# A change to a kernel

A Trainium2 kernel in Tile. Each change is traced through the code before it is run; then its result is given, and at the end why.

## The inputs

From the reference program:

~~~python
D_MODEL = 1024
BATCH = 1
SEQ = 4096
DEPTH = 1
DEC_BATCH = 1
DEC_SEQ = 32
PAST_LEN = 1024
CHUNK = 64
D_CONV = 512
CONV_A_WIDTH = 3
N_HEADS_GDN = 4
HEAD_DIM = 128
D_GDN = N_HEADS_GDN * HEAD_DIM
D_QKV = 3 * D_GDN
CONV_QKV_WIDTH = 4
D_MIX = D_CONV + D_GDN
PROJ_SIZES = (D_CONV, D_CONV, D_CONV, D_CONV, D_QKV, D_GDN, N_HEADS_GDN, N_HEADS_GDN)
D_PROJ = 4 * D_CONV + D_QKV + D_GDN + 2 * N_HEADS_GDN
RMS_EPS = 1e-6
L2_EPS = 1e-6
kernel_name = "hybrid_shortconv_gated_deltanet_stream_step"
_drawn_inputs = setup_inputs
def setup_inputs(seed: int = 0) -> dict:
    key = jax.random.key(seed)
    ks = jax.random.split(key, 16)
    f32 = jnp.float32
    x_prompt = jax.random.normal(ks[0], (BATCH, SEQ, D_MODEL), f32)
    x_sample = jax.random.normal(ks[1], (DEC_BATCH, DEC_SEQ, D_MODEL), f32)
    cache_conv_a = jax.random.normal(ks[2], (DEPTH, DEC_BATCH, CONV_A_WIDTH - 1, D_CONV), f32)
    cache_conv_qkv = jax.random.normal(ks[3], (DEPTH, DEC_BATCH, CONV_QKV_WIDTH - 1, D_QKV), f32)
    state_gdn = 0.1 * jax.random.normal(ks[4], (DEPTH, DEC_BATCH, N_HEADS_GDN, HEAD_DIM, HEAD_DIM), f32)
    ln_pre = 1.0 + 0.01 * jax.random.normal(ks[5], (DEPTH, D_MODEL), f32)
    w_in = jax.random.normal(ks[6], (DEPTH, D_MODEL, D_PROJ), f32) * D_MODEL ** -0.5
    conv_a_w = jax.random.normal(ks[7], (DEPTH, CONV_A_WIDTH, D_CONV), f32) * CONV_A_WIDTH ** -0.5
    conv_qkv_w = jax.random.normal(ks[8], (DEPTH, CONV_QKV_WIDTH, D_QKV), f32) * CONV_QKV_WIDTH ** -0.5
    a_log = jnp.log(jax.random.uniform(ks[9], (DEPTH, N_HEADS_GDN), f32, 1.0, 16.0))
    dt_bias = 0.1 * jax.random.normal(ks[10], (DEPTH, N_HEADS_GDN), f32)
    gdn_norm_w = 1.0 + 0.01 * jax.random.normal(ks[11], (DEPTH, HEAD_DIM), f32)
    w_out = jax.random.normal(ks[12], (DEPTH, D_MIX, D_MODEL), f32) * D_MIX ** -0.5
    ln_post = 1.0 + 0.01 * jax.random.normal(ks[13], (DEPTH, D_MODEL), f32)
    return {"x_prompt": x_prompt, "x_sample": x_sample,
            "cache_conv_a": cache_conv_a, "cache_conv_qkv": cache_conv_qkv, "state_gdn": state_gdn,
            "ln_pre": ln_pre, "w_in": w_in, "conv_a_w": conv_a_w, "conv_qkv_w": conv_qkv_w,
            "a_log": a_log, "dt_bias": dt_bias, "gdn_norm_w": gdn_norm_w,
            "w_out": w_out, "ln_post": ln_post}
def setup_inputs(seed=0):
    import zlib
    import numpy as np
    out = dict(_drawn_inputs(seed))
    spreads = {}
    factors = {'state_gdn': 25.52,
     'ln_pre': 3.383,
     'dt_bias': 4.901,
     'gdn_norm_w': 64.0,
     'ln_post': 42.063,
     'cache_conv_a': 4.179,
     'cache_conv_qkv': 3.889}
    for name, (base, spread) in spreads.items():
        noise = np.random.default_rng([zlib.crc32(name.encode()), seed]).standard_normal(out[name].shape)
        drawn = base * np.exp(spread * noise) if base else spread * noise
        out[name] = __import__('jax').numpy.asarray(drawn.astype(out[name].dtype))
    for name, factor in factors.items():
        out[name] = (out[name] * factor).astype(out[name].dtype)
    return out
~~~

## The kernel

This version passes the check below.

~~~python
import math
from contextlib import ExitStack
import concourse.bass as bass
import concourse.tile as tile
from concourse import mybir
from concourse._compat import with_exitstack
from concourse.masks import make_identity
F16 = mybir.dt.float16
BF16 = mybir.dt.bfloat16
F32 = mybir.dt.float32
I32 = mybir.dt.int32
AF = mybir.ActivationFunctionType
ALU = mybir.AluOpType
PSUM = bass.MemoryType.PSUM
DRAM = bass.MemoryType.DRAM
P = 128
D = 1024
KT = D // P
NH = 4
NB1 = 256
NB2 = 512
EPS = 1e-6
HS = 10
WS = 14
EXP_MASK = 0x7F800000
BIT = 1 << 23
def bc(ap, axis, n):
    shape = list(ap.shape)
    shape.insert(axis, n)
    return ap.unsqueeze(axis).to_broadcast(shape)
@with_exitstack
def hybrid_kernel(
    ctx: ExitStack,
    tc: tile.TileContext,
    x_prompt, x_sample, cache_conv_a, cache_conv_qkv, state_gdn, ln_pre, w_in,
    conv_a_w, conv_qkv_w, a_log, dt_bias, gdn_norm_w, w_out, ln_post,
    y_prompt, y_sample, nca_p, ncq_p, ngd_p, nca_s, ncq_s, ngd_s,
):
    nc = tc.nc
    V, G, A, T = nc.vector, nc.gpsimd, nc.scalar, nc.tensor
    SEQ = x_prompt.shape[1]
    NS = x_sample.shape[1]
    dma = nc.sync.dma_start
    x_p, x_s = x_prompt[0], x_sample[0]
    w_in, w_out = w_in[0], w_out[0]
    cp = ctx.enter_context(tc.tile_pool(name="cp", bufs=1))
    wp = ctx.enter_context(tc.tile_pool(name="wp", bufs=1))
    dp = ctx.enter_context(tc.tile_pool(name="dp", bufs=1, space=DRAM))
    def const(shape, dtype, name):
        return cp.tile(shape, dtype, tag=name, name=name)
    ident = const([P, P], F32, "ident")
    make_identity(nc, ident)
    tri = const([P, P], BF16, "tri")
    G.memset(tri, 1.0)
    G.affine_select(out=tri, in_=tri, pattern=[[1, P]], compare_op=ALU.is_ge, fill=0.0,
                    base=0, channel_multiplier=-1)
    rev = const([P, P], BF16, "rev")
    V.tensor_scalar(rev, tri, -1.0, 1.0, ALU.mult, ALU.add)
    hm = const([P, 1], F32, "hm")
    V.memset(hm[0:64], 1.0)
    V.memset(hm[64:128], 0.0)
    ctr = const([P, P + 1], BF16, "ctr")
    V.tensor_scalar(ctr[:, 0:P], tri, hm, None, ALU.subtract)
    V.tensor_scalar(ctr[:, P:P + 1], hm, -1.0, None, ALU.mult)
    ctr_s = const([NS, NS + 1], BF16, "ctrs")
    V.memset(ctr_s, 0.0)
    V.tensor_copy(ctr_s[:, 0:NS], tri[0:NS, 0:NS])
    ones16 = const([P, P], BF16, "ones16")
    V.memset(ones16, 1.0)
    one1 = const([1, 1], F32, "one1")
    V.memset(one1, 1.0)
    mneg = const([P, P], F32, "mneg")
    G.memset(mneg, 0.0)
    G.affine_select(out=mneg, in_=mneg, pattern=[[1, P]], compare_op=ALU.is_ge, fill=-1e4,
                    base=0, channel_multiplier=-1)
    lnp = const([P, KT], F32, "lnp")
    dma(lnp, ln_pre[0].rearrange("(k p) -> p k", p=P))
    nea = const([P, NH], F32, "nea")
    dma(nea, a_log[0:1, :].to_broadcast([P, NH]))
    A.activation(nea, nea, AF.Exp)
    V.tensor_scalar(nea, nea, -1.0, None, ALU.mult)
    dtb = const([P, NH], F32, "dtb")
    dma(dtb, dt_bias[0:1, :].to_broadcast([P, NH]))
    gwc = const([P, 1], F32, "gwc")
    dma(gwc, gdn_norm_w[0].rearrange("(p o) -> p o", o=1))
    usc = const([P, 32], F32, "usc")
    ug = const([P, 8], F32, "ug")
    cw = const([P, 4, 12], F32, "cw")
    ca = const([P, 3, 4], F32, "ca")
    def rsqrt(x, y, t):
        V.tensor_scalar(t.bitcast(I32), x.bitcast(I32), 1, None, ALU.logical_shift_right)
        V.tensor_scalar(y.bitcast(I32), t.bitcast(I32), -1, float(0x5F3759DF), ALU.mult, ALU.add)
        for _ in range(3):
            V.tensor_tensor(t, y, y, ALU.mult)
            V.scalar_tensor_tensor(t, t, -0.5, x, ALU.mult, ALU.mult)
            V.scalar_tensor_tensor(y, t, 1.5, y, ALU.add, ALU.mult)
    NB2P = SEQ // NB2
    hTd = [dp.tile([P, 2, KT, NB2], F16, tag=f"hTd{i}", name=f"hTd{i}") for i in range(NB2P)]
    hTd_s = dp.tile([P, 2, KT, NS], F16, tag="hTds", name="hTds")
    mgd = [dp.tile([P, NH, NB2], F32, tag=f"mgd{i}", name=f"mgd{i}") for i in range(NB2P)]
    mgd_s = dp.tile([P, NH, NS], F32, tag="mgds", name="mgds")
    wad = [dp.tile([P, 2, KT, P], F16, tag=f"wad{i}", name=f"wad{i}") for i in range(16)]
    blocks1 = [dict(s=1, n=NS, o=0, C=NS, first=True, last=True, id="s")]
    for i in range(SEQ // NB1):
        blocks1.append(dict(s=0, n=NB1, o=i * NB1, C=P, first=i == 0, last=i == SEQ // NB1 - 1, id=str(i)))
    blocks2 = [dict(s=1, n=NS, o=0, first=True, last=True, id="s")]
    for i in range(NB2P):
        blocks2.append(dict(s=0, n=NB2, o=i * NB2, first=i == 0, last=i == NB2P - 1, id=str(i)))
    def w_tile(slot, ct):
        hi = wp.tile([P, KT, P], F16, tag=f"wh{slot}", name=f"wh_{ct}")
        lo = wp.tile([P, KT, P], F16, tag=f"wl{slot}", name=f"wl_{ct}")
        return hi, lo
    W = {}
    wg = wp.tile([P, KT, 16], F16, tag="wg", name="wg")
    pp = ctx.enter_context(tc.tile_pool(name="pp", bufs=2, space=PSUM))
    def bank(tag, shape, nm):
        return pp.tile(shape, F32, tag=tag, bufs=1 if tag in "om" else 2, name=f"{tag}{nm}")
    early = ExitStack()
    late = ExitStack()
    pl = late.enter_context(tc.tile_pool(name="pl", bufs=1, side="right"))
    pe = early.enter_context(tc.tile_pool(name="pe", bufs=1, side="left"))
    def te(shape, dtype, tag, bufs=1, nm=""):
        return pe.tile(shape, dtype, tag=tag, bufs=bufs, name=f"{tag}{nm}")
    def tl(shape, dtype, tag, bufs=1, nm=""):
        return pl.tile(shape, dtype, tag=tag, bufs=bufs, name=f"{tag}{nm}")
    def prep(ct, hi, lo, c0, n, uout=None, urow_out=None):
        w = te([P, D], F32, "xt", 3, f"w{ct}").rearrange("p (k c) -> p k c", k=KT)[:, :, :n]
        dma(w, w_in[:, c0:c0 + n].rearrange("(k p) c -> p k c", p=P))
        V.tensor_tensor(w, w, bc(lnp, 2, n), ALU.mult)
        ab = te([P, D], BF16, "jb", 1, f"w{ct}").rearrange("p (k c) -> p k c", k=KT)[:, :, :n]
        A.activation(ab, w, AF.Abs)
        L = bank("g", [P, P], f"L{ct}")[:, :n]
        for k in range(KT):
            T.matmul(L, ones16, ab[:, k, :], start=k == 0, stop=k == KT - 1)
        e = te([P, P], I32, "we", 1, f"_{ct}")[:, :n]
        V.tensor_scalar(e.bitcast(F32), L, 2.0 ** -100, None, ALU.max)
        V.tensor_scalar(e, e, EXP_MASK, None, ALU.bitwise_and)
        s = te([P, P], I32, "wsc", 1, f"_{ct}")[:, :n]
        V.tensor_scalar(s, e, -1, float((254 + WS) * BIT), ALU.mult, ALU.add)
        V.tensor_tensor(w, w, bc(s.bitcast(F32), 1, KT), ALU.mult)
        A.activation(hi, w, AF.Copy)
        G.tensor_tensor(lo, w, hi, ALU.subtract)
        if urow_out is not None:
            V.tensor_scalar(urow_out.bitcast(I32), e, 1, float(-(WS + HS) * BIT), ALU.mult, ALU.add)
        else:
            u = te([1, P], I32, "wu", 1, f"_{ct}")
            V.tensor_scalar(u, e[0:1, :], 1, float(-(WS + HS) * BIT), ALU.mult, ALU.add)
            up = bank("g", [P, 1], f"u{ct}")
            T.matmul(up, u.bitcast(F32), one1, start=True, stop=True)
            V.tensor_copy(uout, up)
    order = {"exp": None, "silu": None}
    def queued(kind, fn):
        other = order["silu" if kind == "exp" else "exp"]
        if other is not None:
            with tc.issue_after(other):
                i = fn()
        else:
            i = fn()
        order[kind] = getattr(i, "ins", i)
    def xprep(b):
        n = b["n"]
        sfx = "s" if b["s"] else ""
        hi = te([P, KT, NS if b["s"] else NB1], F16, "hhi" + sfx, 1 if b["s"] else 2, b["id"])
        lo = te([P, KT, NS if b["s"] else NB1], F16, "hlo" + sfx, 1 if b["s"] else 2, b["id"])
        src = x_s if b["s"] else x_p
        for t0 in range(0, n, P):
            m = min(P, n - t0)
            nm = f"{b['id']}_{t0}"
            xt = te([P, D], F32, "xt", 3, nm)
            dma(xt[:m], src[b["o"] + t0:b["o"] + t0 + m, :])
            jb = te([P, D], BF16, "jb", 1, nm)
            ss = te([P, 3], F32, "xss", 2, nm)[:m]
            A.activation(jb[:m], xt[:m], AF.Square, accum_out=ss[:, 0:1])
            V.tensor_scalar(ss[:, 0:1], ss[:, 0:1], 2.0 ** (-2 * HS) / D, EPS * 2.0 ** (-2 * HS), ALU.mult, ALU.add)
            rsqrt(ss[:, 0:1], ss[:, 1:2], ss[:, 2:3])
            A.activation(xt[:m], xt[:m], AF.Copy, scale=ss[:, 1:2])
            for q in range(2):
                tp = bank("g", [P, 4, P], f"x{nm}_{q}")
                for k in range(4):
                    T.transpose(tp[:, k, :m], xt[:m, (4 * q + k) * P:(4 * q + k + 1) * P], ident[:m, :m])
                A.activation(hi[:, 4 * q:4 * q + 4, t0:t0 + m], tp[:, :, :m], AF.Copy)
                V.tensor_tensor(lo[:, 4 * q:4 * q + 4, t0:t0 + m], tp[:, :, :m],
                                hi[:, 4 * q:4 * q + 4, t0:t0 + m], ALU.subtract)
        if b["s"]:
            dma(hTd_s[:, 0], hi)
            dma(hTd_s[:, 1], lo)
        else:
            dst, o = hTd[b["o"] // NB2], b["o"] % NB2
            dma(dst[:, 0, :, o:o + n], hi)
            dma(dst[:, 1, :, o:o + n], lo)
        b["hi"], b["lo"] = hi, lo
    def gates(b):
        C = b["C"]
        nch = b["nch"] = b["n"] // C
        nr = nch * NH
        hi, lo = b["hi"], b["lo"]
        nm = b["id"]
        def small(shape, tag, dtype=F32, bufs=2):
            return (tl if tag in ("E3", "bl", "bls") else te)(shape, dtype, tag, bufs, nm)
        gp = bank("g", [P, 2, 16], f"gate{nm}")[:C, :nch]
        for c in range(nch):
            for k in range(KT):
                T.matmul(gp[:, c, :], hi[:, k, c * C:(c + 1) * C], wg[:, k, :], start=k == 0, stop=False)
            for k in range(KT):
                T.matmul(gp[:, c, 0:8], lo[:, k, c * C:(c + 1) * C], wg[:, k, 0:8], start=False, stop=k == KT - 1)
        g16 = small([P, 2, 16], "g16")[:C, :nch]
        V.tensor_copy(g16, gp)
        z = small([P, 2, 8], "gz")[:C, :nch]
        V.tensor_tensor(z, g16[:, :, 0:8], g16[:, :, 8:16], ALU.add)
        V.tensor_tensor(z, z, bc(ug[:C], 1, nch), ALU.mult)
        V.tensor_tensor(z[:, :, 0:4], z[:, :, 0:4], bc(dtb[:C], 1, nch), ALU.add)
        ex = small([P, 2, 8], "gex")[:C, :nch]
        V.scalar_tensor_tensor(ex[:, :, 0:4], z[:, :, 0:4], -1.0, z[:, :, 0:4], ALU.mult, ALU.min)
        V.tensor_scalar(ex[:, :, 4:8], z[:, :, 4:8], -1.0, None, ALU.mult)
        queued("exp", lambda: A.activation(ex, ex, AF.Exp))
        u = small([P, 2, 8], "gu")[:C, :nch]
        V.tensor_scalar(u, ex, 1.0, None, ALU.add)
        sp = small([P, 2, 4], "gsp")[:C, :nch]
        queued("exp", lambda: A.activation(sp, u[:, :, 0:4], AF.Ln))
        ru = small([P, 2, 8], "ru")[:C, :nch]
        V.reciprocal(ru, u)
        beta = small([P, 2, NH], "beta")[:C, :nch]
        V.tensor_copy(beta, ru[:, :, 4:8])
        V.scalar_tensor_tensor(u[:, :, 0:4], u[:, :, 0:4], 1.0, ex[:, :, 0:4], ALU.subtract, ALU.subtract)
        V.tensor_tensor(u[:, :, 0:4], u[:, :, 0:4], ru[:, :, 0:4], ALU.mult)
        V.tensor_tensor(sp, sp, u[:, :, 0:4], ALU.subtract)
        V.scalar_tensor_tensor(sp, z[:, :, 0:4], 0.0, sp, ALU.max, ALU.add)
        V.tensor_tensor(sp, sp, bc(nea[:C], 1, nch), ALU.mult)
        spf = sp.rearrange("p c h -> p (c h)")
        g3 = small([P, 3, 8], "g3", BF16)[:C, :, :nr]
        V.tensor_copy(g3[:, 0], spf)
        V.tensor_tensor(spf, spf, g3[:, 0], ALU.subtract)
        V.tensor_copy(g3[:, 1], spf)
        V.tensor_tensor(g3[:, 2], spf, g3[:, 1], ALU.subtract)
        cm = ctr if C == P else ctr_s
        cs = bank("g", [P, 512], f"cs{nm}")
        pc = cs[:C, 0:9 * nr].rearrange("p (t a e) -> p t a e", t=3, a=3)
        for t, m in enumerate((rev[:C, :C], tri[:C, :C], cm[:C, :C])):
            T.matmul(pc[:, t], m, g3, start=True, stop=True)
        prow = cs[:nr, 128:128 + C + 1]
        for a in range(3):
            T.matmul(prow, g3[:, a, :], cm[:C, :C + 1], start=a == 0, stop=a == 2)
        T.transpose(cs[:nr, 288:288 + C], beta.rearrange("p c h -> p (c h)"), ident[:C, :C])
        E3 = small([P, 4, 8], "E3", bufs=3)[:, :, :nr]
        V.tensor_reduce(E3[:C, 1:4], pc.rearrange("p t a e -> p t e a"), axis=mybir.AxisListType.X, op=ALU.add)
        row = small([8, P + 1], "row", bufs=1)[:nr, :C + 1]
        V.tensor_copy(row, prow)
        brow = small([8, P], "brow", bufs=1)[:nr, :C]
        V.tensor_copy(brow, cs[:nr, 288:288 + C])
        nb = C // 32
        gd = dp.tile([8, P + 1], F32, tag="gd", bufs=2, name=f"gd{nm}")[:nr, :C + 1]
        dma(gd, row)
        bd = dp.tile([8, P], F32, tag="bd", bufs=2, name=f"bd{nm}")[:nr, :C]
        dma(bd, brow)
        sfx = "s" if b["s"] else ""
        bl = small([P, 32], "bl" + sfx, bufs=1)
        if nr * nb < 32:
            V.memset(bl, 0.0)
        for g in range(4):
            dma(bl[32 * g:32 * g + nr * nb], bd.rearrange("r (b i) -> r b i", i=32))
        b["bl"] = bl
        b["gd"], b["E3"] = gd, E3
        E3v = E3.rearrange("p t (c h) -> p t c h", h=NH)
        b["egl"], b["ed"], b["e1"], b["beta"] = E3v[:, 0], E3v[:C, 1], E3v[:C, 2], beta
    def decays(b):
        C, nch, E3 = b["C"], b["nch"], b["E3"]
        nr = nch * NH
        sfx = "s" if b["s"] else ""
        gB = te([P, nr, C + 1], F32, "gB" + sfx, 1, b["id"])
        dma(gB, b["gd"].unsqueeze(0).to_broadcast([P, nr, C + 1]))
        V.tensor_tensor(E3[:, 0], gB[:, :, C - 1], gB[:, :, C], ALU.subtract)
        def exps():
            if C < P:
                A.activation(E3[:, 0], E3[:, 0], AF.Exp)
                return A.activation(E3[:C, 1:3], E3[:C, 1:3], AF.Exp)
            return A.activation(E3[:, 0:3], E3[:, 0:3], AF.Exp)
        queued("exp", exps)
        E = gB[:C, :, :C]
        for c in range(nch):
            for i in range(c * NH, (c + 1) * NH):
                V.scalar_tensor_tensor(E[:, i], E[:, i], E3[:C, 3, i:i + 1], mneg[:C, :C], ALU.subtract, ALU.min)
            queued("exp", lambda: A.activation(E[:, c * NH:(c + 1) * NH], E[:, c * NH:(c + 1) * NH], AF.Exp))
        b["E"] = E
    def proj(b, cts, nm):
        n = b["n"]
        pt = bank("pj", [P, 2, NB1], f"{b['id']}_{nm}")
        for i, ct in enumerate(cts):
            wh, wl = W[ct]
            for k in range(KT):
                T.matmul(pt[:, i, :n], wh[:, k, :], b["hi"][:, k, :n], start=k == 0, stop=False)
                T.matmul(pt[:, i, :n], wh[:, k, :], b["lo"][:, k, :n], start=False, stop=False)
                T.matmul(pt[:, i, :n], wl[:, k, :], b["hi"][:, k, :n], start=False, stop=k == KT - 1)
        return pt
    def qkv_pair(b, c0, dst):
        n = b["n"]
        pt = proj(b, (16 + c0, 17 + c0), f"c{c0}")
        u = te([P, 2, 3 + NB1], F32, "u", 2, f"{b['id']}_{c0}")
        V.tensor_copy(u[:, :, 0:3], b["hist"][:, c0:c0 + 2, :])
        A.activation(u[:, :, 3:3 + n], pt[:, :, :n], AF.Copy)
        V.tensor_copy(b["hist_new"][:, c0:c0 + 2, :], u[:, :, n:n + 3])
        for i in range(2):
            d = dst[:, i]
            V.tensor_scalar(d, u[:, i, 0:n], cw[:, 0, c0 + i:c0 + i + 1], None, ALU.mult)
            for j in range(1, 4):
                V.scalar_tensor_tensor(d, u[:, i, j:j + n], cw[:, j, c0 + i:c0 + i + 1], d, ALU.mult, ALU.add)
        queued("silu", lambda: A.activation(dst, dst, AF.Silu))
    def z_pair(b, c0):
        n = b["n"]
        pt = proj(b, (28 + c0, 29 + c0), f"z{c0}")
        for i in range(2):
            queued("silu", lambda: A.activation(b["zg"][:, c0 + i, :n], pt[:, i, :n], AF.Silu,
                                                scale=usc[:, 28 + c0 + i:29 + c0 + i]))
    def stage1(b, c):
        C = b["C"]
        qk = b["qk"]
        sl = slice(c * C, (c + 1) * C)
        ss = b["ss"]
        nm = f"{b['id']}_{c}"
        jk = te([P, P], BF16, "jk", 2, nm)
        for x in range(2):
            tp = bank("g", [P, NH, P], f"t{x}{nm}")
            for h in range(NH):
                T.transpose(tp[:C, h, :], qk[:, h, x, sl], ident)
            for h in range(NH):
                A.activation(jk[:C], tp[:C, h, :], AF.Square, accum_out=ss[:, c, x, h:h + 1])
            if x == 0:
                kd = tl([P, NH, P], F32, "kd", 4, nm)[:C]
                V.tensor_tensor(kd, tp[:C], bc(b["ed"][:, c], 2, P), ALU.mult)
                b["kd"].append(kd)
        M = tl([P, NH, P], F32, "M", 4, nm)[:C, :, :C]
        at = tl([P, NH, P], F32, "at", 4, nm)[:C]
        E = b["E"][:, c * NH:(c + 1) * NH]
        for g in range(2):
            gq = bank("g", [P, 2, 2, P], f"q{g}{nm}")[:C, :, :, :C]
            for h in range(2):
                T.matmul(gq[:, h], qk[:, 2 * g + h, 0, sl], qk[:, 2 * g + h, :, sl], start=True, stop=True)
            V.tensor_tensor(M[:, 2 * g:2 * g + 2], gq[:, :, 0], E[:, 2 * g:2 * g + 2], ALU.mult)
            V.tensor_tensor(at[:, 2 * g:2 * g + 2, :C], gq[:, :, 1], E[:, 2 * g:2 * g + 2], ALU.mult)
        b["M"].append(M)
        b["at"].append(at)
        for q in range(C // 32):
            s = slice(32 * q, 32 * q + 32)
            dma(b["lad"][c, :, q].rearrange("h j i -> j h i"), M[s, :, s])
    def rnorms(b):
        C, nch = b["C"], b["nch"]
        r = te([P, 2, 2, NH], F32, "r", 2, b["id"])[:C, :nch]
        rf = r.rearrange("p c x h -> p (c x h)")
        rt = te([P, 2, 2, NH], F32, "rt", 2, b["id"])[:C, :nch].rearrange("p c x h -> p (c x h)")
        sf = b["ss"].rearrange("p c x h -> p (c x h)")
        V.tensor_scalar(sf, sf, EPS, None, ALU.add)
        rsqrt(sf, rf, rt)
        sm = tl([P, 5, 2, NH], F32, "sm", 3, b["id"])[:C, :, :nch]
        rk, rq = r[:, :, 0], r[:, :, 1]
        br, nb_, nbe, cc, c2 = (sm[:, i] for i in range(5))
        V.tensor_tensor(br, b["beta"], rk, ALU.mult)
        V.scalar_tensor_tensor(nb_, br, -1.0, rk, ALU.mult, ALU.mult)
        V.tensor_tensor(nbe, nb_, b["e1"], ALU.mult)
        V.tensor_scalar(cc, rq, P ** -0.5, None, ALU.mult)
        V.scalar_tensor_tensor(c2, cc, 1.0 / P, cc, ALU.mult, ALU.mult)
        b.update(br=br, nb_=nb_, nbe=nbe, cc=cc, c2=c2)
    def subst(b):
        nb = b["C"] // 32
        nl = b["nch"] * NH * nb
        la = tl([P, 32, 32], F32, "la", 1, b["id"])
        lt = tl([P, 32, 8], F32, "lt", 1, b["id"])
        if nl < 32:
            G.memset(la, 0.0)
        for g in range(4):
            dma(la[32 * g:32 * g + nl], b["lad"].rearrange("c h q j i -> (c h q) j i"))
        rl = tl([P, 32], F32, "rl", 1, b["id"])
        V.tensor_scalar(rl, la.rearrange("p a b -> p (a b)")[:, ::33], EPS, None, ALU.add)
        V.reciprocal(rl, rl)
        V.tensor_tensor(rl, rl, b["bl"], ALU.mult)
        G.memset(lt, 0.0)
        for g in range(4):
            G.memset(lt.rearrange("p a b -> p (a b)")[32 * g:32 * g + 32, 64 * g:64 * g + 64:9], 1.0)
        G.tensor_tensor(la, la, bc(rl, 1, 32), ALU.mult)
        for j in range(31):
            r, w = 31 - j, min(j + 1, 8)
            tm = tl([P, 192], F32, "ltm", 1, f"{b['id']}_{j}")[:, :r * w].rearrange("p (r w) -> p r w", w=w)
            G.tensor_tensor(tm, bc(la[:, j, j + 1:32], 2, w), bc(lt[:, j, 0:w], 1, r), ALU.mult)
            G.tensor_tensor(lt[:, j + 1:32, 0:w], lt[:, j + 1:32, 0:w], tm, ALU.subtract)
        ltd = dp.tile([4, 32, 256], F32, tag="ltd", bufs=2, name=f"ltd{b['id']}")
        dma(ltd.rearrange("g l f -> (g l) f"), lt.rearrange("p a b -> p (a b)"))
        b["Tc"] = []
        for c in range(b["nch"]):
            tcl = te([P, NH, 32], F32, "Tcs", 1, "s") if b["s"] else tl([P, NH, 32], F32, "Tc", 2, f"{b['id']}_{c}")
            tcl = tcl[:b["C"]]
            src = ltd[:, c * NH * nb:(c + 1) * NH * nb].rearrange("g (h q) f -> g h (q f)", q=nb)
            src = src.rearrange("g h (p e) -> p h g e", e=8)
            for h in range(NH):
                dma(tcl[:, h].rearrange("p (g e) -> p g e", e=8), src[:, h])
            b["Tc"].append(tcl)
    NU = 2
    Us = [tl([P, NH, P], F32, f"U{i}") for i in range(NU)]
    for u in Us:
        G.memset(u, 0.0)
    ucount = [0]
    def merge(b, c):
        C = b["C"]
        nb = C // 32
        Tc, M, nb_ = b["Tc"][c], b["M"][c], b["nb_"]
        U = Us[ucount[0] % NU]
        ucount[0] += 1
        b["U"].append(U)
        for q in range(nb):
            s = slice(32 * q, 32 * q + 32)
            V.transpose(U[s, :, s], Tc[s])
        if nb == 1:
            return
        nm = f"{b['id']}_{c}"
        X = tl([P, NH, 32], F32, "X", 1, nm)
        pm = bank("m", [P, 512], nm)
        px = pm[:, 0:128].rearrange("p (h e) -> p h e", h=NH)
        pu = pm[:, 128:256].rearrange("p (h e) -> p h e", h=NH)
        pt = pm[0:64, 256:512].rearrange("p (h e) -> p h e", h=NH)
        py = pm[:, 0:256].rearrange("p (h e) -> p h e", h=NH)
        pv = pt
        for q in (0, 2):
            s0, s1 = slice(32 * q, 32 * q + 32), slice(32 * q + 32, 32 * q + 64)
            for h in range(NH):
                T.matmul(px[s1, h], M[s0, h, s1], Tc[s0, h], start=True, stop=True)
            V.tensor_tensor(X[s1], px[s1], bc(nb_[s1, c], 2, 32), ALU.mult)
        for q in (0, 2):
            s0, s1 = slice(32 * q, 32 * q + 32), slice(32 * q + 32, 32 * q + 64)
            for h in range(NH):
                T.matmul(pu[s0, h], X[s1, h], U[s1, h, s1], start=True, stop=True)
            A.activation(U[s0, :, s1], pu[s0], AF.Copy)
        for h in range(NH):
            T.transpose(pt[:, h], U[0:64, h, 0:64], ident[:64, :64])
        Y = tl([P, NH, 64], F32, "Y", 1, nm)
        T1 = Y[0:64]
        A.activation(T1, pt, AF.Copy)
        for h in range(NH):
            T.matmul(py[64:128, h], M[0:64, h, 64:128], T1[:, h], start=True, stop=True)
        V.tensor_tensor(Y[64:128], py[64:128], bc(nb_[64:128, c], 2, 64), ALU.mult)
        for h in range(NH):
            T.matmul(pv[:, h], Y[64:128, h], U[64:128, h, 64:128], start=True, stop=True)
        A.activation(U[0:64, :, 64:128], pv, AF.Copy)
    state = {}
    def rec_a(b, c):
        C = b["C"]
        nm = f"{b['id']}_{c}"
        sl = slice(c * C, (c + 1) * C)
        qk, v, U, kd = b["qk"], b["v"], b["U"][c], b["kd"][c]
        S = state[b["s"]]
        vt = bank("r", [P, NH, P], f"t{nm}")[:C]
        for h in range(NH):
            T.transpose(vt[:, h], v[:, h, sl], ident)
        R = tl([P, NH, P], F32, "R", 2, nm)[:C]
        for h in range(NH):
            A.activation(R[:, h], vt[:, h], AF.Copy, scale=b["br"][:, c, h:h + 1])
        pk = bank("r", [P, NH, P], f"k{nm}")[:C]
        for h in range(NH):
            T.matmul(pk[:, h], qk[:, h, 0, sl], S[:, h], start=True, stop=True)
        for h in range(NH):
            V.scalar_tensor_tensor(R[:, h], pk[:, h], b["nbe"][:, c, h:h + 1], R[:, h], ALU.mult, ALU.add)
        pq = bank("r", [P, NH, P], f"q{nm}")[:C]
        for h in range(NH):
            T.matmul(pq[:, h], qk[:, h, 1, sl], S[:, h], start=True, stop=True)
        o = tl([P, NH, P], F32, "o", 2, nm)[:C]
        for h in range(NH):
            A.activation(o[:, h], pq[:, h], AF.Copy, scale=b["e1"][:, c, h:h + 1])
        pv = bank("r", [P, NH, P], f"v{nm}")[:C]
        for h in range(NH):
            T.matmul(pv[:, h], U[:C, h, :C], R[:, h], start=True, stop=True)
        vn = tl([P, NH, P], F32, "vn", 1, nm)[:C]
        A.activation(vn, pv, AF.Copy)
        pS = bank("r", [P, NH, P], f"S{nm}")
        for h in range(NH):
            T.matmul(pS[:, h], kd[:, h], vn[:, h], start=True, stop=True)
        Sn = tl([P, NH, P], F32, "S", 3, nm)
        for h in range(NH):
            V.scalar_tensor_tensor(Sn[:, h], S[:, h], b["egl"][:, c, h:h + 1], pS[:, h], ALU.mult, ALU.add)
        state[b["s"]] = Sn
        b["rec"] = (o, vn)
    def rec_b(b, c):
        C = b["C"]
        nm = f"{b['id']}_{c}"
        sl = slice(c * C, (c + 1) * C)
        o, vn = b["rec"]
        po = bank("o", [P, NH, P], f"o{nm}")[:C]
        for h in range(NH):
            T.matmul(po[:, h], b["at"][c][:, h, :C], vn[:, h], start=True, stop=True)
        V.tensor_tensor(o, o, po, ALU.add)
        so = tl([P, 3, NH], F32, "so", 2, nm)[:C]
        jk = b["at"][c]
        for h in range(NH):
            A.activation(jk[:, h], o[:, h], AF.Square, accum_out=so[:, 0, h:h + 1])
        f = so[:, 1]
        V.tensor_tensor(so[:, 0], so[:, 0], b["c2"][:, c], ALU.mult)
        V.tensor_scalar(so[:, 0], so[:, 0], EPS, None, ALU.add)
        rsqrt(so[:, 0], f, so[:, 2])
        V.tensor_tensor(f, f, b["cc"][:, c], ALU.mult)
        V.tensor_tensor(o, o, bc(f, 2, P), ALU.mult)
        pm = bank("o", [P, NH, P], f"m{nm}")[:, :, :C]
        for h in range(NH):
            T.transpose(pm[:, h], o[:, h], ident[:C, :C])
        mg = b["zg"][:, :, sl]
        V.scalar_tensor_tensor(mg, pm, gwc, mg, ALU.mult, ALU.mult)
        if b["s"]:
            dma(mgd_s, mg)
        else:
            o0 = b["o"] + c * C
            dma(mgd[o0 // NB2][:, :, o0 % NB2:o0 % NB2 + C], mg)
    def setup_block(b):
        b["nch"] = b["n"] // b["C"]
        b["qk"] = tl([P, NH, 2, NB1], F32, "qk", 3, b["id"])
        b["v"] = tl([P, NH, NB1], F32, "v", 2, b["id"])
        b["zg"] = tl([P, NH, NB1], F32, "zg", 2, b["id"])
        b["hist_new"] = te([P, 12, 3], F32, "hist", 4, b["id"])
        b["ss"] = te([P, 2, 2, NH], F32, "ss", 2, b["id"])[:b["C"], :b["nch"]]
        nb = b["C"] // 32
        b["lad"] = dp.tile([2, NH, 4, 32, 32], F32, tag=f"lad{nb}", bufs=2, name=f"lad{b['id']}")[:b["nch"], :, :nb]
        b["kd"], b["M"], b["at"], b["U"] = [], [], [], []
    def prep_b(ct):
        W[ct] = w_tile(ct - 16, ct)
        prep(ct, W[ct][0], W[ct][1], ct * P, P, uout=usc[:, ct:ct + 1])
        if ct < 28:
            c = ct - 16
            V.tensor_tensor(cw[:, :, c], cw[:, :, c], usc[:, ct:ct + 1].to_broadcast([P, 4]), ALU.mult)
    wa_next = [0]
    def prep_a():
        ct = wa_next[0]
        if ct >= 16:
            return
        wa_next[0] += 1
        hl = te([P, D], F32, "xt", 3, f"wa{ct}").bitcast(F16).rearrange("p (x k c) -> p x k c", x=2, k=KT)
        prep(ct, hl[:, 0], hl[:, 1], ct * P, P, uout=usc[:, ct:ct + 1])
        dma(wad[ct], hl)
    def init_hist(b, ct):
        c = ct - 16
        inv = te([P, 1], I32, "inv", 2, f"{ct}")
        V.tensor_scalar(inv, usc[:, ct:ct + 1].bitcast(I32), -1, float(254 * BIT), ALU.mult, ALU.add)
        V.tensor_scalar(b["hist"][:, c], hq[:, :, c], inv.bitcast(F32), None, ALU.mult)
    def out_hist(b):
        ho = te([P, 3, 12], F32, "ho", 1, b["id"])
        V.tensor_tensor(ho.rearrange("p j c -> p c j"), b["hist_new"], bc(usc[:, 16:28], 2, 3), ALU.mult)
        hp = bank("g", [36, P], f"ho{b['id']}")
        T.transpose(hp, ho.rearrange("p j c -> p (j c)"), ident)
        hr = te([36, P], F32, "cst", 1, "hr" + b["id"])
        V.tensor_copy(hr, hp)
        dma((ncq_s if b["s"] else ncq_p)[0, 0].rearrange("j (c p) -> (j c) p", p=P), hr)
    def out_state(b):
        dma((ngd_s if b["s"] else ngd_p)[0, 0].rearrange("h k v -> k h v"), state[b["s"]])
    groups = [blocks1[0:2]] + [[b] for b in blocks1[2:]]
    smp = blocks1[0]
    xprep(smp)
    prep("g", wg[:, :, 0:8], wg[:, :, 8:16], 4096, 8, urow_out=ug)
    xprep(blocks1[1])
    cst = te([48, P], F32, "cst")
    dma(cst, conv_qkv_w[0].rearrange("j (c p) -> (j c) p", p=P))
    cps = bank("g", [P, 48], "cst")
    T.transpose(cps, cst, ident[:48, :48])
    V.tensor_copy(cw.rearrange("p j c -> p (j c)"), cps)
    cst2 = te([36, P], F32, "cst")
    dma(cst2, cache_conv_qkv[0, 0].rearrange("j (c p) -> (j c) p", p=P))
    cps2 = bank("g", [P, 36], "cst2")
    T.transpose(cps2, cst2, ident[:36, :36])
    hq = te([P, 3, 12], F32, "hq")
    V.tensor_copy(hq.rearrange("p j c -> p (j c)"), cps2)
    S0 = tl([P, NH, P], F32, "S", 3, "s0")
    dma(S0, state_gdn[0, 0].rearrange("h k v -> k h v"))
    state[1] = S0
    Z0 = tl([P, NH, P], F32, "S", 3, "z0")
    V.memset(Z0, 0.0)
    state[0] = Z0
    for b in groups[0]:
        gates(b)
        decays(b)
        b["hist"] = te([P, 12, 3], F32, "hist", 4, f"i{b['id']}")
    V.memset(blocks1[1]["hist"], 0.0)
    steps = [("k", 4), ("k", 6), ("q", 0), ("q", 2), ("v", 8), ("v", 10), ("z", 0), ("z", 2)]
    def finish(prevs, si):
        for p in prevs:
            n = p["nch"]
            if si == 0:
                merge(p, 0)
            elif si == 1:
                if n > 1:
                    merge(p, 1)
                rec_a(p, 0)
            elif si == 2:
                rec_b(p, 0)
                if n > 1:
                    rec_a(p, 1)
            elif si == 3:
                if n > 1:
                    rec_b(p, 1)
                if p["last"]:
                    out_state(p)
    prevs = []
    for gi, grp in enumerate(groups):
        for b in grp:
            setup_block(b)
            if gi:
                b["hist"] = groups[gi - 1][-1]["hist_new"]
        for si, (kind, c0) in enumerate(steps):
            if gi == 0:
                for c in (c0, c0 + 1):
                    ct = (28 if kind == "z" else 16) + c
                    prep_b(ct)
                    if kind != "z":
                        init_hist(smp, ct)
            for b in grp:
                n = b["n"]
                if kind == "z":
                    z_pair(b, c0)
                elif kind == "v":
                    qkv_pair(b, c0, b["v"][:, c0 - 8:c0 - 6, :n])
                else:
                    h0 = c0 % 4
                    qkv_pair(b, c0, b["qk"][:, h0:h0 + 2, 0 if kind == "k" else 1, :n])
            finish(prevs, si)
            if si == 2 and gi + 1 < len(groups):
                xprep(groups[gi + 1][0])
            if si in (4, 5):
                for b in grp:
                    if si - 4 < b["nch"]:
                        stage1(b, si - 4)
            if si == 5:
                for b in grp:
                    rnorms(b)
                    subst(b)
            if si == 3 and gi + 1 < len(groups):
                gates(groups[gi + 1][0])
            if si == 6 and gi >= 1 or si == 2 and gi == 4:
                prep_a()
        if gi + 1 < len(groups):
            decays(groups[gi + 1][0])
        for b in grp:
            if b["last"]:
                out_hist(b)
        prevs = grp
    while wa_next[0] < 16:
        prep_a()
    early.close()
    for si in range(4):
        finish(prevs, si)
    late.close()
    pe2 = ctx.enter_context(tc.tile_pool(name="pe2", bufs=1, side="left", reuse_waits="tile"))
    pl2 = ctx.enter_context(tc.tile_pool(name="pl2", bufs=1, side="right", reuse_waits="tile"))
    def t2(shape, dtype, tag, bufs=1, nm=""):
        return pe2.tile(shape, dtype, tag=tag, bufs=bufs, name=f"{tag}{nm}")
    def t3(shape, dtype, tag, bufs=1, nm=""):
        return pl2.tile(shape, dtype, tag=tag, bufs=bufs, name=f"{tag}{nm}")
    for a in range(4):
        for g in (2, 1, 0, 3):
            ct = 4 * g + a
            W[ct] = w_tile(ct, ct)
            dma(W[ct][0], wad[ct][:, 0])
            dma(W[ct][1], wad[ct][:, 1])
    csa = t2([12, P], F32, "csta")
    dma(csa, conv_a_w[0].rearrange("j (c p) -> (j c) p", p=P))
    cpa = bank("g", [P, 12], "cpa")
    T.transpose(cpa, csa, ident[:12, :12])
    uu = t2([P, 4], F32, "uu")
    V.tensor_tensor(uu, usc[:, 4:8], usc[:, 8:12], ALU.mult)
    inv = t2([P, 4], I32, "inva")
    V.tensor_scalar(inv, uu.bitcast(I32), -1, float(254 * BIT), ALU.mult, ALU.add)
    V.tensor_tensor(ca, cpa.rearrange("p (j c) -> p j c", c=4), bc(uu, 1, 3), ALU.mult)
    csa2 = t2([8, P], F32, "csta", 1, "2")
    dma(csa2, cache_conv_a[0, 0].rearrange("j (c p) -> (j c) p", p=P))
    cpa2 = bank("g", [P, 8], "cpa2")
    T.transpose(cpa2, csa2, ident[:8, :8])
    hsa = t2([P, 4, 2], F32, "hista", 4, "s")
    V.tensor_tensor(hsa.rearrange("p c j -> p j c"), cpa2.rearrange("p (j c) -> p j c", c=4),
                    bc(inv.bitcast(F32), 1, 2), ALU.mult)
    hza = t2([P, 4, 2], F32, "hista", 4, "z")
    V.memset(hza, 0.0)
    lnq = t3([P, D], F32, "lnq")
    woh = t3([P, KT, D], F16, "woh")
    wol = t3([P, KT, D], F16, "wol")
    rm = t3([P, KT], F32, "rm")
    def prep_out(m):
        w = t3([P, D], F32, "xr", 2, f"w{m}")
        dma(w, w_out[m * P:(m + 1) * P, :])
        jk = t3([P, D], F32, "y", 1, f"w{m}")
        L = t3([P, 1], F32, "woL", 2, f"{m}")
        A.activation(jk, w, AF.Abs, accum_out=L)
        e = t3([P, 2], I32, "woe", 2, f"{m}")
        V.tensor_scalar(L, L, 2.0 ** -100, None, ALU.max)
        V.tensor_scalar(e[:, 0:1], L.bitcast(I32), EXP_MASK, None, ALU.bitwise_and)
        V.tensor_scalar(e[:, 1:2], e[:, 0:1], -1, float((254 + WS) * BIT), ALU.mult, ALU.add)
        V.tensor_scalar(rm[:, m:m + 1].bitcast(I32), e[:, 0:1], 1, float(-WS * BIT), ALU.mult, ALU.add)
        V.tensor_scalar(w, w, e[:, 1:2].bitcast(F32), None, ALU.mult)
        A.activation(woh[:, m], w, AF.Copy)
        V.tensor_tensor(wol[:, m], w, woh[:, m], ALU.subtract)
    def a_start(b, i):
        n = b["n"]
        if b["s"]:
            hTs = t2([P, 2, KT, NB2], F16, "hT", 2, "s").rearrange("p x k n -> p (x k n)")
            b["hT"] = hTs[:, 0:2 * KT * NS].rearrange("p (x k n) -> p x k n", x=2, k=KT)
            dma(b["hT"], hTd_s)
            b["hist"] = hsa
        else:
            b["hT"] = t2([P, 2, KT, NB2], F16, "hT", 2, b["id"])
            dma(b["hT"], hTd[b["o"] // NB2])
            b["hist"] = hza if b["first"] else blocks2[i - 1]["hist_new"]
        b["hist_new"] = t2([P, 4, 2], F32, "hista", 4, b["id"])
        sfx = "s" if b["s"] else ""
        b["ma"] = []
        b["mg"] = None
    def a_tile(b, a):
        n = b["n"]
        hT = b["hT"]
        pts = []
        for g, tag in ((2, "pj"), (1, "pj"), (0, "g"), (3, "g")):
            pt = bank(tag, [P, NB2], f"a{b['id']}_{a}_{g}")[:, :n]
            wh, wl = W[4 * g + a]
            for k in range(KT):
                T.matmul(pt, wh[:, k], hT[:, 0, k, :n], start=k == 0, stop=False)
                T.matmul(pt, wh[:, k], hT[:, 1, k, :n], start=False, stop=False)
                T.matmul(pt, wl[:, k], hT[:, 0, k, :n], start=False, stop=k == KT - 1)
            pts.append(pt)
        pX, pC, pB, pZ = pts
        nm = f"{b['id']}_{a}"
        xs = t2([P, NB2], F32, "xs", 1, nm)[:, :n]
        A.activation(xs, pX, AF.Copy)
        cx = t2([P, 2 + NB2], F32, "cx", 1, nm)
        V.tensor_copy(cx[:, 0:2], b["hist"][:, a])
        V.tensor_tensor(cx[:, 2:2 + n], pC, xs, ALU.mult)
        V.tensor_copy(b["hist_new"][:, a], cx[:, n:n + 2])
        cv = xs
        V.tensor_scalar(cv, cx[:, 0:n], ca[:, 0, a:a + 1], None, ALU.mult)
        for j in (1, 2):
            V.scalar_tensor_tensor(cv, cx[:, j:j + n], ca[:, j, a:a + 1], cv, ALU.mult, ALU.add)
        V.scalar_tensor_tensor(cv, pB, usc[:, a:a + 1], cv, ALU.mult, ALU.mult)
        if b["s"]:
            y = t2([P, NS], F32, "mas", 4, nm)
        else:
            y = t2([P, NB2], F32, "ma", 5, nm)
        A.activation(y, pZ, AF.Silu, scale=usc[:, 12 + a:13 + a])
        V.tensor_tensor(y, cv, y, ALU.mult)
        b["ma"].append(y)
    def mix_pair(b):
        n = b["n"]
        if b["s"]:
            mg = t3([P, NH, NS], F32, "mgs", 1, "s")
            dma(mg, mgd_s)
        else:
            mg = t3([P, NH, NB2], F32, "mg", 1, b["id"])
            dma(mg, mgd[b["o"] // NB2])
        mix = b["ma"] + [mg[:, h] for h in range(NH)]
        ap_ = bank("r", [P, NB2], f"am{b['id']}")[:, :n]
        for i, m in enumerate((4, 5, 6, 7, 0, 1, 2, 3)):
            ab = t3([P, NB2], BF16, "mab", 2, f"{b['id']}_{m}")[:, :n]
            A.activation(ab, mix[m], AF.Abs, scale=rm[:, m:m + 1])
            T.matmul(ap_, ones16, ab, start=i == 0, stop=i == KT - 1)
        e = t3([P, NB2], I32, "me", 1, b["id"])[:, :n]
        V.tensor_scalar(e.bitcast(F32), ap_, 2.0 ** -100, None, ALU.max)
        V.tensor_scalar(e, e, EXP_MASK, None, ALU.bitwise_and)
        s = t3([P, NB2], I32, "msc", 1, b["id"])[:, :n]
        V.tensor_scalar(s, e, -1, float((254 + WS) * BIT), ALU.mult, ALU.add)
        V.tensor_scalar(e[0:1], e[0:1], 1, float(-WS * BIT), ALU.mult, ALU.add)
        nt = (n + P - 1) // P
        ip = bank("r", [P, 4], f"ip{b['id']}")
        for t in range(nt):
            m = min(P, n - t * P)
            T.matmul(ip[:m, t:t + 1], e[0:1].bitcast(F32)[:, t * P:t * P + m], one1, start=True, stop=True)
        iv = t3([P, 4], F32, "iv", 2, b["id"])
        V.tensor_copy(iv[:min(P, n), :nt], ip[:min(P, n), :nt])
        if b["s"]:
            mh, ml = (t3([P, KT, NS], F16, x, 1, "s") for x in ("mhs", "mls"))
        else:
            mh, ml = (t3([P, KT, NB2], F16, x, 1, b["id"]) for x in ("mh", "ml"))
        for m in range(KT):
            V.scalar_tensor_tensor(mix[m], mix[m], rm[:, m:m + 1], s.bitcast(F32), ALU.mult, ALU.mult)
            A.activation(mh[:, m], mix[m], AF.Copy)
            V.tensor_tensor(ml[:, m], mix[m], mh[:, m], ALU.subtract)
        b["pair"] = (mh, ml, iv)
    def out_tile(b, t):
        mh, ml, iv = b["pair"]
        src, dst = (x_s, y_sample[0]) if b["s"] else (x_p, y_prompt[0])
        m = min(P, b["n"] - t * P)
        r0 = b["o"] + t * P
        ts = slice(t * P, t * P + m)
        nm = f"{b['id']}_{t}"
        xt = t3([P, D], F32, "xr", 2, nm)[:m]
        dma(xt, src[r0:r0 + m, :])
        ss = t3([P, 4], F32, "oss", 2, nm)[:m]
        y = t3([P, D], F32, "y", 1, nm)[:m]
        ops = []
        for hf, tag in enumerate(("r", "om"[t % 2])):
            op = bank(tag, [P, 512], f"w{nm}")[:m]
            cs = slice(hf * 512, hf * 512 + 512)
            for k in range(KT):
                T.matmul(op, mh[:, k, ts], woh[:, k, cs], start=k == 0, stop=False)
                T.matmul(op, mh[:, k, ts], wol[:, k, cs], start=False, stop=False)
                T.matmul(op, ml[:, k, ts], woh[:, k, cs], start=False, stop=k == KT - 1)
            A.activation(y[:, cs], op, AF.Square, scale=iv[:m, t:t + 1], accum_out=ss[:, hf:hf + 1])
            ops.append(op)
        V.tensor_tensor(ss[:, 0:1], ss[:, 0:1], ss[:, 1:2], ALU.add)
        V.tensor_scalar(ss[:, 0:1], ss[:, 0:1], 1.0 / D, EPS, ALU.mult, ALU.add)
        rsqrt(ss[:, 0:1], ss[:, 1:2], ss[:, 2:3])
        V.tensor_tensor(ss[:, 1:2], ss[:, 1:2], iv[:m, t:t + 1], ALU.mult)
        for hf, op in enumerate(ops):
            cs = slice(hf * 512, hf * 512 + 512)
            V.scalar_tensor_tensor(y[:, cs], op, ss[:, 1:2], lnq[:m, cs], ALU.mult, ALU.mult)
        G.tensor_tensor(xt, y, xt, ALU.add)
        dma(dst[r0:r0 + m, :], xt)
    def out_conv_a(b):
        ho = t2([P, 2, 4], F32, "hoa", 1, b["id"])
        V.tensor_tensor(ho.rearrange("p j c -> p c j"), b["hist_new"], bc(uu, 2, 2), ALU.mult)
        hp = bank("g", [8, P], f"hoa{b['id']}")
        T.transpose(hp, ho.rearrange("p j c -> p (j c)"), ident)
        hr = t2([8, P], F32, "csta", 1, "hr" + b["id"])
        V.tensor_copy(hr, hp)
        dma((nca_s if b["s"] else nca_p)[0, 0].rearrange("j (c p) -> (j c) p", p=P), hr)
    def out_block(b):
        for t in range((b["n"] + P - 1) // P):
            out_tile(b, t)
    sb, pb = blocks2[0], blocks2[1:]
    a_start(sb, 0)
    for a in range(4):
        a_tile(sb, a)
    out_conv_a(sb)
    dma(lnq, ln_post[0:1, :].to_broadcast([P, D]))
    a_start(pb[0], 1)
    for a in range(4):
        a_tile(pb[0], a)
    for m in range(KT):
        prep_out(m)
    mix_pair(sb)
    out_block(sb)
    for i, b in enumerate(pb):
        mix_pair(b)
        if i + 1 < len(pb):
            a_start(pb[i + 1], i + 2)
            a_tile(pb[i + 1], 0)
        out_block(b)
        if i + 1 < len(pb):
            for a in range(1, 4):
                a_tile(pb[i + 1], a)
        else:
            out_conv_a(b)
_INS = ["x_prompt", "x_sample", "cache_conv_a", "cache_conv_qkv", "state_gdn", "ln_pre", "w_in",
        "conv_a_w", "conv_qkv_w", "a_log", "dt_bias", "gdn_norm_w", "w_out", "ln_post"]
def _outs(seq, dec):
    return [
        ((1, seq, D), "float32"), ((1, dec, D), "float32"),
        ((1, 1, 2, 512), "float32"), ((1, 1, 3, 1536), "float32"), ((1, 1, NH, P, P), "float32"),
        ((1, 1, 2, 512), "float32"), ((1, 1, 3, 1536), "float32"), ((1, 1, NH, P, P), "float32"),
    ]
def kernel(**inputs):
    import numpy as _np
    import concourse.bacc as _bacc
    from concourse.bass_utils import run_bass_kernel_spmd as _run
    nc = _bacc.Bacc("TRN2", target_bir_lowering=False, num_devices=1)
    arrays, args = {}, []
    for name in _INS:
        a = _np.ascontiguousarray(inputs[name])
        arrays[f"in_{name}_dram"] = a
        args.append(nc.dram_tensor(f"in_{name}_dram", a.shape, mybir.dt.from_np(a.dtype), kind="ExternalInput").ap())
    outs = _outs(inputs["x_prompt"].shape[1], inputs["x_sample"].shape[1])
    for i, (shape, dtype) in enumerate(outs):
        args.append(nc.dram_tensor(f"out_{i}_dram", shape, mybir.dt.from_np(_np.dtype(dtype)), kind="ExternalOutput").ap())
    with tile.TileContext(nc, schedule_with_timeline_sim=True) as tc:
        hybrid_kernel(tc, *args)
    r = _run(nc, [arrays], core_ids=[0])
    return tuple(r.results[0][f"out_{i}_dram"] for i in range(len(outs)))
~~~

## The check

Each version is built for the chip and then run in the instruction-level simulator with its race detector on. The run must end, and the outputs must be finite and agree with the reference within bounds. A version can fail by a data race, a semaphore race, a deadlock, NaN or inf, wrong values, a read of memory that it has not written, or a refusal by the build. The simulator fills memory that was never written with NaN and refuses most reads of bytes that still belong to an earlier tile. Tile gives a tile its slot at its first write; tiles of one tag take their slots in the order in which the code first writes them, while other ready work may be reordered; a deadlock over slots is found when the kernel is built.

## Change 1, to the kernel above

~~~diff
--- before.py
+++ after.py
@@ -126,10 +126,11 @@
     def prep(ct, hi, lo, c0, n, uout=None, urow_out=None):
         w = te([P, D], F32, "xt", 3, f"w{ct}").rearrange("p (k c) -> p k c", k=KT)[:, :, :n]
         dma(w, w_in[:, c0:c0 + n].rearrange("(k p) c -> p k c", p=P))
-        V.tensor_tensor(w, w, bc(lnp, 2, n), ALU.mult)
+        first = ct == "g" or ct >= 16
+        (G if first else V).tensor_tensor(w, w, bc(lnp, 2, n), ALU.mult)
         ab = te([P, D], BF16, "jb", 1, f"w{ct}").rearrange("p (k c) -> p k c", k=KT)[:, :, :n]
         A.activation(ab, w, AF.Abs)
-        L = bank("g", [P, P], f"L{ct}")[:, :n]
+        L = bank("r" if first else "m", [P, P], f"L{ct}")[:, :n]
         for k in range(KT):
             T.matmul(L, ones16, ab[:, k, :], start=k == 0, stop=k == KT - 1)
         e = te([P, P], I32, "we", 1, f"_{ct}")[:, :n]
@@ -139,13 +140,13 @@
         V.tensor_scalar(s, e, -1, float((254 + WS) * BIT), ALU.mult, ALU.add)
         V.tensor_tensor(w, w, bc(s.bitcast(F32), 1, KT), ALU.mult)
         A.activation(hi, w, AF.Copy)
-        G.tensor_tensor(lo, w, hi, ALU.subtract)
+        (V if first and ct != "g" and ct % 2 else G).tensor_tensor(lo, w, hi, ALU.subtract)
         if urow_out is not None:
             V.tensor_scalar(urow_out.bitcast(I32), e, 1, float(-(WS + HS) * BIT), ALU.mult, ALU.add)
         else:
             u = te([1, P], I32, "wu", 1, f"_{ct}")
             V.tensor_scalar(u, e[0:1, :], 1, float(-(WS + HS) * BIT), ALU.mult, ALU.add)
-            up = bank("g", [P, 1], f"u{ct}")
+            up = bank("o" if first else "m", [P, 1], f"u{ct}")
             T.matmul(up, u.bitcast(F32), one1, start=True, stop=True)
             V.tensor_copy(uout, up)
     order = {"exp": None, "silu": None}
@@ -546,13 +547,14 @@
     groups = [blocks1[0:2]] + [[b] for b in blocks1[2:]]
     smp = blocks1[0]
     xprep(smp)
-    prep("g", wg[:, :, 0:8], wg[:, :, 8:16], 4096, 8, urow_out=ug)
-    xprep(blocks1[1])
     cst = te([48, P], F32, "cst")
     dma(cst, conv_qkv_w[0].rearrange("j (c p) -> (j c) p", p=P))
     cps = bank("g", [P, 48], "cst")
     T.transpose(cps, cst, ident[:48, :48])
     V.tensor_copy(cw.rearrange("p j c -> p (j c)"), cps)
+    prep_b(20)
+    xprep(blocks1[1])
+    prep_b(21)
     cst2 = te([36, P], F32, "cst")
     dma(cst2, cache_conv_qkv[0, 0].rearrange("j (c p) -> (j c) p", p=P))
     cps2 = bank("g", [P, 36], "cst2")
@@ -565,9 +567,8 @@
     Z0 = tl([P, NH, P], F32, "S", 3, "z0")
     V.memset(Z0, 0.0)
     state[0] = Z0
+    prep("g", wg[:, :, 0:8], wg[:, :, 8:16], 4096, 8, urow_out=ug)
     for b in groups[0]:
-        gates(b)
-        decays(b)
         b["hist"] = te([P, 12, 3], F32, "hist", 4, f"i{b['id']}")
     V.memset(blocks1[1]["hist"], 0.0)
     steps = [("k", 4), ("k", 6), ("q", 0), ("q", 2), ("v", 8), ("v", 10), ("z", 0), ("z", 2)]
@@ -596,10 +597,15 @@
             if gi:
                 b["hist"] = groups[gi - 1][-1]["hist_new"]
         for si, (kind, c0) in enumerate(steps):
+            if gi == 0 and si == 4:
+                for b in grp:
+                    gates(b)
+                    decays(b)
             if gi == 0:
                 for c in (c0, c0 + 1):
                     ct = (28 if kind == "z" else 16) + c
-                    prep_b(ct)
+                    if ct not in W:
+                        prep_b(ct)
                     if kind != "z":
                         init_hist(smp, ct)
             for b in grp:
@@ -622,7 +628,7 @@
                 for b in grp:
                     rnorms(b)
                     subst(b)
-            if si == 3 and gi + 1 < len(groups):
+            if si == (3 if gi else 6) and gi + 1 < len(groups):
                 gates(groups[gi + 1][0])
             if si == 6 and gi >= 1 or si == 2 and gi == 4:
                 prep_a()
~~~

### Trace

1. The diff, in order.
- `prep`: adds `first`. The lnp multiply goes to G for `first` tiles. `L` leaves PSUM tag "g" for "r" (first) or "m".
- `prep`: `lo` goes to V for odd `first` tiles. `up` leaves "g" for "o" (first) or "m".
- Prologue: `cst`/`cw` load moves ahead. `prep_b(20)` and `prep_b(21)` go around `xprep(blocks1[1])`. `prep("g")` moves later.
- `gates`/`decays` of group 0 move into the loop at gi 0, si 4.
- `prep_b` is guarded by `ct not in W`.
- `gates` of group 1 moves from si 3 to si 6; later groups stay at si 3.

2. Does the `first` expression evaluate for every argument? `ct == "g" or ct >= 16` stops before comparing a string. `first and ct != "g" and ct % 2` stops at the second term for "g". For ct 20 the remainder is 0, giving G; for 21 it gives V; for `prep_a` values 0..15 `first` is False, giving G. All of them evaluate.

3. Are the engine choices legal? `G.tensor_tensor(w, w, bc(lnp, 2, n), ALU.mult)` has w in SBUF tag "xt" and lnp in SBUF, both F32. GpSimd cannot access PSUM, by the Trainium skill's PSUM page, but no operand here is PSUM. The V form reads F32 w and F16 hi, and writes F16 lo, all SBUF, the same kind of operation as `wol` in `prep_out`. G after DMA, then A Abs, then V scaling are cross-engine dependencies through tile w, which Tile's tracking orders. Both placements are legal.

4. PSUM total: g 2, pj 2, r 2, o 1, m 1, which is 8 banks. `bank` computes bufs from the tag, so "m" and "o" remain 1 each. L is [P,128] F32, 512 bytes; up is 4 bytes per partition. Each fits a bank, and no tag is new.

5. Can L and up, both "m" with one buffer in `prep_a`, block each other? L's last reader is `V.tensor_scalar(e.bitcast(F32), L, ...)`. `u` is computed from e, then `T.matmul(up, ...)` writes. L is released by an instruction that up already follows in data, so there is no cycle. The next L needs up's `V.tensor_copy(uout, up)`, which waits only on the matmul.

6. Does "m" cross `merge`? At gi 1, merges come at si 0 and 1 (pm for smp 0 returns before allocation as nb is 1; pm for block 0 chunks 0 and 1). `prep_a` comes at si 6. At gi 4, si 2, `prep_a` follows both merges of si 0 and 1. Every pm has all its readers traced before the next L. Last trip: gi 1..16 exist, since there are 16 prompt blocks and group 0 holds the first: groups number 16, so gi 1..15 give 15 calls plus one at gi 4, making 16. The trailing loop runs none, and the final `finish` merges follow. No mutual hold arises.

7. "r" and "o" in group 0: `prevs` is empty in gi 0, so `rec_a` and `rec_b` allocate nothing. L("r") and up("o") are used by ct 20, 21, "g", then 22, 23, 16.. to 31. Each is read by V and released before gi 1. Matmuls start with `start=k == 0`, which clears the bits for the bank, and L's whole `[:, :n]` is written before reading. No second accumulation group shares that bank while L is open.

8. Who writes what the early `prep_b(20)` reads? lnp by DMA, ones16 and one1 by V, all above. `cw[:, :, 4]` is multiplied in place; `V.tensor_copy(cw..., cps)` now stands above the call, so it is scaled after loading. `prep_b` writes `usc[:, 20]`. `w_tile(4, 20)` uses slots wh4/wl4, and `wp` exists. The `def prep_b` lies above the prologue.

9. First loop trips: si 0, c 4 and 5 give ct 20 and 21, both in W, so they are skipped and cw is not scaled twice. `init_hist(smp, 20)` still runs; hq and `b["hist"]` are set by then. si 1 gives 22, 23, prepared. si 2 gives 16, 17. si 6 gives z ct 28, 29; key absent, prepared. "g" is not a W key.

10. Is any gate result read before si 4 in gi 0? `qkv_pair` at si 0..3 reads W, hi, lo, cw, hist. `stage1` at si 4 reads `b["ed"]` and `b["E"]`, after the moved calls. `rnorms` at si 5 reads beta and e1; `subst` reads bl. `setup_block` sets nch itself. `gates` reads wg and ug, written by the `prep("g")` before the loop. Every key exists in time.

11. Do slots close with the later gates? `bl` has one buffer: block 0 at si 4, read in `subst` at si 5, block 1 at si 6, looser than before. `beta` has two: smp, block 0, then block 1 at si 6 needs smp's `rnorms` at si 5. E3 has three: smp, block 0, block 1; block 2 at gi 1 si 3 needs smp's `rec_a` at si 1. `hhi` has two: blocks 0 and 1; block 2's xprep at gi 1 si 2 needs block 0's projections and gates, all traced in gi 0. gB: block 1's `decays` at the end of gi 0 follows block 0's `stage1`.

12. Could `issue_after` form a cycle? Exps at si 4 now follow the q silu of si 3, and the v silu of si 4 follows `decays`' exps. Those exps need hi, lo, wg and the gd DMA, none of which needs a v silu. At si 6 block 1's exps follow the z silu; si 7 silus follow the exps; gates' inputs come from xprep at si 2. The added edges all point backwards in the traced order on ACT.

13. Shared "xt" (3), "jb" (1) and "cst" (1): the new order is smp xprep, cst, 20, block 0 xprep, 21, cst2, "g". In each, jb's readers (matmuls to L) precede the next writer and cst's transpose precedes cst2's DMA. Nothing holds one tag while waiting on a later tile of another.

14. Weighing. The arithmetic is unchanged apart from engine choice. The riskiest new access is the single-buffer "m" bank shared by L, up and merge; it closes because `V.tensor_scalar(e.bitcast(F32), L, ...)` ends L before `up` is written. The second is the in-place cw scaling, closed by the moved `V.tensor_copy` and `if ct not in W`. A pass is the forecast, with a small remainder for slot interactions in the scheduler.

Verdict before the run: it passes the check (chance of passing: 90 in 100).

### Result

The version passed the check.

## Why change 1 passed

A near version deadlocked:

~~~text
DeadlockException: Deadlock detected!
Tile bl0_1380 (needed by I-1381, InstDMACopy from kernel.py::261) is waiting for a slot of tag 'bl' of pool 'pl' (bufs=1); all of that tag's slots are held by bl1_1217.
Tile lt1_3454 (needed by I-3463, InstMemset from kernel.py::375) is waiting for a slot of tag 'lt' of pool 'pl' (bufs=1); all of that tag's slots are held by lt0_2045.
Tile la1_3453 (needed by I-3455, InstDMACopy from kernel.py::370) is waiting for a slot of tag 'la' of pool 'pl' (bufs=1); all of that tag's slots are held by la0_2044.
[cut]
~~~

From that version to this one:

~~~diff
--- before.py
+++ after.py
@@ -548,7 +548,4 @@
     smp = blocks1[0]
     xprep(smp)
-    prep_b(20)
-    xprep(blocks1[1])
-    prep_b(21)
     cst = te([48, P], F32, "cst")
     dma(cst, conv_qkv_w[0].rearrange("j (c p) -> (j c) p", p=P))
@@ -556,4 +553,7 @@
     T.transpose(cps, cst, ident[:48, :48])
     V.tensor_copy(cw.rearrange("p j c -> p (j c)"), cps)
+    prep_b(20)
+    xprep(blocks1[1])
+    prep_b(21)
     cst2 = te([36, P], F32, "cst")
     dma(cst2, cache_conv_qkv[0, 0].rearrange("j (c p) -> (j c) p", p=P))
@@ -629,5 +629,5 @@
                     rnorms(b)
                     subst(b)
-            if si == 3 and gi + 1 < len(groups):
+            if si == (3 if gi else 6) and gi + 1 < len(groups):
                 gates(groups[gi + 1][0])
             if si == 6 and gi >= 1 or si == 2 and gi == 4:
~~~

The place most easily broken is the order in which the prompt blocks take the `bl` slot. `gates` takes it with `small([P, 32], "bl" + sfx, bufs=1)`. Its reader is `V.tensor_tensor(rl, rl, b["bl"], ALU.mult)` in `subst`.

Change 1 moves block 0's `gates` to gi 0, si 4. The line `if si == (3 if gi else 6) and gi + 1 < len(groups):` moves block 1's to si 6, so the written order is bl0, `subst` of block 0 at si 5, then bl1.

The near version kept `if si == 3`, so bl1 was first written one step ahead of bl0. The message shows `bl0_1380` waiting on `bl1_1217`. By the code, bl1 is freed only after block 1's `subst`. That needs `la1_3453`, which waits on `la0_2044`, as `lt1_3454` waits on `lt0_2045`. Those are held by block 0's `subst`, which needs bl0. The ring closes.

The deciding rule is the stated Tile rule that tiles of one tag get slots in written order. The message shows the holders, and the code supplies the link from bl0 back to la0 and lt0. In the original kernel the prologue's `gates(b)` put bl0 ahead of the same `si == 3` line. The sample does not join the ring, since its tag is `bls`.

On a chip. No chip run of this version is shown, and a pass in the simulator leaves that open.

The trace in hindsight. The forecast was right. Step 11 decided it: bl0 at si 4, its reader at si 5, bl1 at si 6. It did not single out the si 6 condition as what keeps bl0 first, and step 14 named the "m" bank as the riskiest access instead.

Step 6 is false in "gi 1..16 exist": with 16 groups the last gi is 15, as the rest of that sentence then counts. Step 7 is false in "L("r") and up("o") are used by ct 20, 21, "g"": `prep("g", ...)` passes `urow_out=ug` and allocates only L. Neither alters the finding.

The pass settles the doubt in step 14 about slot interactions in the scheduler for this build.

To carry over. When a change delays the call that first writes a one-buffer tile for one block, check that the next block's call on the same tag still comes later in written order.
